# Hymba-style block: short convolution, RG-LRU, squared-ReLU MLP, RMS norms

A Trainium2 kernel in Tile, and a series of changes to it. Each change is traced through the code, then its result is given.

The kernel walks four blocks of 512 tokens; each runs the input projections, the gated LRU and short-conv branches, the output projection, and an MLP whose second matmul uses a seven-product Winograd scheme (`Quad`) for all but the last 512 rows of `w2`. The operands of the projection, gate and MLP matmuls are split into a rounded `hi` and a remainder `lo`, and three passes per product restore precision. Most SBUF temporaries share tag `t` (28 slots), the weights listed in `units` share tag `w` (14 slots), and PSUM tiles share tag `ps` (four tiles of two banks). Inside the MLP loop, `prepare` runs up to `LEAD` steps ahead of `multiply`, while the next block's `x` and `xT` tiles are loaded and normalized. Tile derives the waits from code order, and only the startup pins ScalarE, VectorE and TensorE to code order through `manual_schedule`.

## The reference

~~~python
import math
import jax, jax.numpy as jnp
from jax import lax
import numpy as np
D_MODEL = 1024
BATCH = 1
SEQ = 2048
DEPTH = 1
HEAD_DIM = 64
CONV_WIDTH = D_MODEL // 2
CONV_GROUPS = CONV_WIDTH // HEAD_DIM
CONV_K = 3
LRU_WIDTH = D_MODEL
LRU_HEADS = LRU_WIDTH // HEAD_DIM
LRU_CONV_K = 4
LRU_C = 8.0
MIX_WIDTH = CONV_WIDTH + LRU_WIDTH
IN_COLS = 3 * CONV_WIDTH + 2 * LRU_WIDTH
D_FF = 4 * D_MODEL
EPS = 1e-6
kernel_name = "hymba_style_shortconv_rglru_block"
def rmsnorm(x, g):
    xf = x.astype(jnp.float32)
    y = xf * lax.rsqrt(jnp.mean(xf * xf, axis=-1, keepdims=True) + EPS)
    return (y * g.astype(jnp.float32)).astype(x.dtype)
def causal_dwconv(x, w):
    k_len = w.shape[0]
    s = x.shape[1]
    xp = jnp.pad(x, ((0, 0), (k_len - 1, 0), (0, 0)))
    y = w[0] * xp[:, 0:s]
    for k in range(1, k_len):
        y = y + w[k] * xp[:, k:k + s]
    return y
def block_diag_linear(x, w, b):
    bt, s, _ = x.shape
    xh = x.reshape(bt, s, LRU_HEADS, HEAD_DIM)
    y = jnp.einsum('bshi,hij->bshj', xh, w).reshape(bt, s, LRU_WIDTH)
    return y + b
def rg_lru(x, w_a, b_a, w_x, b_x, lam):
    r = jax.nn.sigmoid(block_diag_linear(x, w_a, b_a).astype(jnp.float32))
    i = jax.nn.sigmoid(block_diag_linear(x, w_x, b_x).astype(jnp.float32))
    log_a = -LRU_C * r * jax.nn.softplus(-lam.astype(jnp.float32))
    a = jnp.exp(log_a)
    mult = jnp.sqrt(-jnp.expm1(2.0 * log_a))
    bx = mult * (i * x.astype(jnp.float32))
    def combine(lhs, rhs):
        a1, b1 = lhs
        a2, b2 = rhs
        return a1 * a2, a2 * b1 + b2
    _, h = lax.associative_scan(combine, (a, bx), axis=1)
    return h.astype(x.dtype)
def setup_inputs(seed: int = 0) -> dict:
    key = jax.random.key(seed)
    ks = jax.random.split(key, 20)
    L = DEPTH
    nrm = jax.random.normal
    x = nrm(ks[0], (BATCH, SEQ, D_MODEL), jnp.float32)
    norm_mix_g = 1.0 + 0.02 * nrm(ks[1], (L, D_MODEL), jnp.float32)
    w_in = nrm(ks[2], (L, D_MODEL, IN_COLS), jnp.float32) * D_MODEL ** -0.5
    conv_w = nrm(ks[3], (L, CONV_K, CONV_WIDTH), jnp.float32) * CONV_K ** -0.5
    rnn_conv_w = nrm(ks[4], (L, LRU_CONV_K, LRU_WIDTH), jnp.float32) * LRU_CONV_K ** -0.5
    rnn_conv_b = 0.01 * nrm(ks[5], (L, LRU_WIDTH), jnp.float32)
    w_a = nrm(ks[6], (L, LRU_HEADS, HEAD_DIM, HEAD_DIM), jnp.float32) * HEAD_DIM ** -0.5
    b_a = 0.01 * nrm(ks[7], (L, LRU_WIDTH), jnp.float32)
    w_x = nrm(ks[8], (L, LRU_HEADS, HEAD_DIM, HEAD_DIM), jnp.float32) * HEAD_DIM ** -0.5
    b_x = 0.01 * nrm(ks[9], (L, LRU_WIDTH), jnp.float32)
    a_c = jax.random.uniform(ks[10], (L, LRU_WIDTH), jnp.float32, 0.9, 0.999)
    s = a_c ** (1.0 / LRU_C)
    lru_lambda = jnp.log(s) - jnp.log1p(-s)
    g_norm_conv = 1.0 + 0.02 * nrm(ks[11], (L, CONV_WIDTH), jnp.float32)
    g_norm_rnn = 1.0 + 0.02 * nrm(ks[12], (L, LRU_WIDTH), jnp.float32)
    w_out = nrm(ks[13], (L, MIX_WIDTH, D_MODEL), jnp.float32) * MIX_WIDTH ** -0.5
    norm_mlp_g = 1.0 + 0.02 * nrm(ks[14], (L, D_MODEL), jnp.float32)
    w_mlp_in = nrm(ks[15], (L, D_MODEL, D_FF), jnp.float32) * D_MODEL ** -0.5
    w_mlp_out = nrm(ks[16], (L, D_FF, D_MODEL), jnp.float32) * D_FF ** -0.5
    final_norm_g = 1.0 + 0.02 * nrm(ks[17], (D_MODEL,), jnp.float32)
    return {"x": x, "norm_mix_g": norm_mix_g, "w_in": w_in, "conv_w": conv_w,
            "rnn_conv_w": rnn_conv_w, "rnn_conv_b": rnn_conv_b,
            "w_a": w_a, "b_a": b_a, "w_x": w_x, "b_x": b_x,
            "lru_lambda": lru_lambda, "g_norm_conv": g_norm_conv,
            "g_norm_rnn": g_norm_rnn, "w_out": w_out, "norm_mlp_g": norm_mlp_g,
            "w_mlp_in": w_mlp_in, "w_mlp_out": w_mlp_out,
            "final_norm_g": final_norm_g}
def reference(x, norm_mix_g, w_in, conv_w, rnn_conv_w, rnn_conv_b, w_a, b_a,
              w_x, b_x, lru_lambda, g_norm_conv, g_norm_rnn, w_out,
              norm_mlp_g, w_mlp_in, w_mlp_out, final_norm_g):
    split_pts = [CONV_WIDTH, 2 * CONV_WIDTH, 3 * CONV_WIDTH,
                 3 * CONV_WIDTH + LRU_WIDTH]
    for l in range(DEPTH):
        h = rmsnorm(x, norm_mix_g[l])
        u = jnp.einsum('bsd,dc->bsc', h, w_in[l])
        gate_b, gate_c, v, x_r, g = jnp.split(u, split_pts, axis=-1)
        y_conv = gate_b * causal_dwconv(gate_c * v, conv_w[l])
        xr = causal_dwconv(x_r, rnn_conv_w[l]) + rnn_conv_b[l]
        y_rnn = rg_lru(xr, w_a[l], b_a[l], w_x[l], b_x[l], lru_lambda[l])
        y_rnn = y_rnn * jax.nn.gelu(g)
        y = jnp.concatenate([rmsnorm(y_conv, g_norm_conv[l]),
                             rmsnorm(y_rnn, g_norm_rnn[l])], axis=-1)
        x = x + jnp.einsum('bsc,cd->bsd', y, w_out[l])
        h = rmsnorm(x, norm_mlp_g[l])
        z = jnp.square(jax.nn.relu(jnp.einsum('bsd,df->bsf', h, w_mlp_in[l])))
        x = x + jnp.einsum('bsf,fd->bsd', z, w_mlp_out[l])
    return rmsnorm(x, final_norm_g)
_drawn_inputs = setup_inputs
def setup_inputs(seed=0):
    import zlib
    import numpy as np
    out = dict(_drawn_inputs(seed))
    spreads = {}
    factors = {'b_a': 28.086,
     'b_x': 21.869,
     'g_norm_conv': 82.129,
     'g_norm_rnn': 62.939,
     'norm_mlp_g': 13.776,
     'final_norm_g': 23.358}
    for name, (base, spread) in spreads.items():
        noise = np.random.default_rng([zlib.crc32(name.encode()), seed]).standard_normal(out[name].shape)
        drawn = base * np.exp(spread * noise) if base else spread * noise
        out[name] = __import__('jax').numpy.asarray(drawn.astype(out[name].dtype))
    for name, factor in factors.items():
        out[name] = (out[name] * factor).astype(out[name].dtype)
    return out
~~~

## The kernel

This version passes the check below.

~~~python
from contextlib import ExitStack
import concourse.bass as bass
import concourse.tile as tile
from concourse import mybir
from concourse._compat import with_exitstack
from concourse.masks import make_identity
F32 = mybir.dt.float32
F32R = mybir.dt.float32r
AF = mybir.ActivationFunctionType
ALU = mybir.AluOpType
MUL, ADD, SUB, MAX = ALU.mult, ALU.add, ALU.subtract, ALU.max
P = 128
SEQ = 2048
D = 1024
KD = D // P
TB = 512
NB = SEQ // TB
NT = TB // P
NLRU = 8
NCONV = 4
COL_B, COL_C, COL_V, COL_X, COL_G = 0, 512, 1024, 1536, 2560
DFF = 4096
NS = DFF // 512
EPS = 1e-6
SLOTS = 42
WARM = 6
WSLOTS = 14
AHEAD = 2
OUT_AHEAD = 2
LEAD = 5
XLOAD = 12
XSQ = 13
XTLOAD = 13
XNORM = 15
ZPOOL = True
ROWS = [
    ("conv_w", 12),
    ("rnn_conv_w", 32),
    ("rnn_conv_b", 8),
    ("b_a", 8),
    ("b_x", 8),
    ("lru_lambda", 8),
    ("g_norm_conv", 4),
    ("g_norm_rnn", 8),
]
@with_exitstack
def block_kernel(
    ctx: ExitStack,
    tc: tile.TileContext,
    x,
    norm_mix_g,
    w_in,
    conv_w,
    rnn_conv_w,
    rnn_conv_b,
    w_a,
    b_a,
    w_x,
    b_x,
    lru_lambda,
    g_norm_conv,
    g_norm_rnn,
    w_out,
    norm_mlp_g,
    w_mlp_in,
    w_mlp_out,
    final_norm_g,
    x_t,
    out,
):
    nc = tc.nc
    V = nc.vector
    x = x[0]
    w_in = w_in[0]
    w_out = w_out[0]
    w1 = w_mlp_in[0]
    w2 = w_mlp_out[0]
    outf = out[0]
    cp = ctx.enter_context(tc.tile_pool(name="cp", bufs=1))
    hp = ctx.enter_context(tc.tile_pool(name="hp", bufs=2))
    tp = ctx.enter_context(tc.tile_pool(name="tp", bufs=SLOTS - WSLOTS))
    wp = ctx.enter_context(tc.tile_pool(name="wp", bufs=WSLOTS))
    sp = ctx.enter_context(tc.tile_pool(name="sp", bufs=4))
    psp = ctx.enter_context(
        tc.tile_pool(name="psp", bufs=4, space=bass.MemoryType.PSUM)
    )
    def temp(name, shape=(P, 2, TB), dt=F32):
        return tp.tile(list(shape), dt, tag="t", name=name)
    def wtile(name, shape, dt=F32):
        return wp.tile(list(shape), dt, tag="w", name=name)
    def psum(name, shape=(P, 2, TB)):
        return psp.tile(list(shape), F32, tag="ps", name=name)
    def small(name):
        return sp.tile([P, NT], F32, tag=name, name=name)
    def src_col(w, col):
        v = w[:, col : col + 256].rearrange("(k p) c -> p k c", p=P)
        return [v[:, 0:4, :], v[:, 4:8, :]], (P, 4, 256)
    def src_row(w, row):
        v = w[row : row + 256, :].rearrange("(j p) n -> p j n", p=P)
        return [v[:, 0:1, :], v[:, 1:2, :]], (P, 1, D)
    def src_quad(w, row):
        v = w[row : row + 512, :].rearrange("(h j p) n -> p h j n", p=P, j=2)
        return [
            v[:, i, :, 512 * c : 512 * c + 512] for i in range(2) for c in range(2)
        ], (P, 2, 512)
    units = []
    for b in range(NB):
        for pr in range(4):
            units.append(("x%d" % pr, src_col(w_in, COL_X + 256 * pr)))
            units.append(("g%d" % pr, src_col(w_in, COL_G + 256 * pr)))
        for pr in range(2):
            for nm, col in (("c", COL_C), ("v", COL_V), ("b", COL_B)):
                units.append((nm + str(pr), src_col(w_in, col + 256 * pr)))
        for pr in range(4):
            units.append(("oB%d" % pr, src_row(w_out, 512 + 256 * pr)))
        for pr in range(2):
            units.append(("oA%d" % pr, src_row(w_out, 256 * pr)))
        for g in range(2 * NS):
            units.append(("m%d" % g, src_col(w1, 256 * g)))
        for j in range(2):
            units.append(("r%d" % j, src_row(w2, DFF - 512 + 256 * j)))
    raws = {}
    splits = {}
    cursor = [0]
    def load_tiles(srcs, shape, name, new):
        tiles = []
        for s in srcs:
            r = new(name, shape)
            nc.sync.dma_start(r, s)
            tiles.append(r)
        return tiles
    def split_into(hi, lo, src, lo_engine=None):
        nc.scalar.copy(hi, src)
        (lo_engine or V).tensor_tensor(lo, src, hi.bitcast(F32), SUB)
    def load_unit(u):
        if u < len(units) and u not in raws and u not in splits:
            raws[u] = load_tiles(*units[u][1], "raw", wtile)
    def split_unit(u, lo_engine=None):
        if u >= len(units) or u in splits:
            return
        load_unit(u)
        shape = units[u][1][1]
        his, los = [], []
        for r in raws.pop(u):
            hi = wtile("w_hi", shape, F32R)
            lo = wtile("w_lo", shape, F32R)
            split_into(hi, lo, r, lo_engine)
            his.append(hi)
            los.append(lo)
        splits[u] = (his, los)
    def take(nm, ahead=AHEAD, lo_engine=None):
        u = cursor[0]
        assert units[u][0] == nm, (units[u][0], nm)
        cursor[0] += 1
        for v in range(u + 1, u + ahead + 1):
            load_unit(v)
        if ahead:
            load_unit(u + ahead + 1)
        for v in range(u + 1, u + ahead + 1):
            split_unit(v, lo_engine)
        return splits.pop(u)
    def passes(s, m):
        return [(s[0], m[0]), (s[0], m[1]), (s[1], m[0])]
    def mm_cols(ps, w, h, j, lo=0, hi=TB, ks=range(KD)):
        for k in ks:
            pl = passes(w, h)
            for i, (ws, hs) in enumerate(pl):
                nc.tensor.matmul(
                    ps[:, j, lo:hi],
                    ws[k // 4][:, k % 4, j * P : (j + 1) * P],
                    hs[:, k, lo:hi],
                    start=k == 0 and i == 0,
                    stop=k == KD - 1 and i == len(pl) - 1,
                )
    def col_unit(nm, h, ahead=AHEAD):
        w = take(nm, ahead)
        ps = psum("ps_" + nm[0])
        for ks in (range(4), range(4, KD)):
            for j in range(2):
                mm_cols(ps, w, h, j, ks=ks)
        return ps
    def mm_rows(ps, y, w, j, t, first, final):
        pl = passes(y, w)
        for i, (ys, ws) in enumerate(pl):
            for half in range(2):
                nc.tensor.matmul(
                    ps[:, half, :],
                    ys[:, j, t * P : (t + 1) * P],
                    ws[j][:, 0, half * 512 : (half + 1) * 512],
                    start=first and i == 0,
                    stop=final and i == len(pl) - 1,
                )
    ident = cp.tile([P, P], F32, name="ident")
    make_identity(nc, ident)
    ones = cp.tile([P, P], F32, name="ones")
    nc.gpsimd.memset(ones, 1.0)
    xt = {}
    xtt = {}
    def load_x(b, ths=(0, 1)):
        for th in ths:
            for dh in range(2):
                r = temp("x")
                r0 = b * TB + th * 256
                nc.sync.dma_start(
                    r,
                    x[r0 : r0 + 256, dh * 512 : dh * 512 + 512].rearrange(
                        "(t p) d -> p t d", p=P
                    ),
                )
                xt[b, th, dh] = r
    def load_xt(b, ths=None):
        for q in range(2 if ths else 4):
            r = temp("xT", (P, 4, 256) if ths else (P, 2, TB))
            if ths:
                th = ths[0]
                c0 = b * TB + th * 256
                src = x_t[q * 512 : q * 512 + 512, c0 : c0 + 256]
                xtt[b, q, th] = r
            else:
                src = x_t[q * 256 : q * 256 + 256, b * TB : b * TB + TB]
                xtt[b, q] = r
            nc.sync.dma_start(r, src.rearrange("(k p) s -> p k s", p=P))
    def x_half(b, t, dh):
        return xt[b, t // 2, dh][:, t % 2, :]
    def gain(src):
        g = temp("gain", (P, D))
        nc.sync.dma_start(g, src[None, :].broadcast_to([P, D]))
        return g
    def gate_tiles():
        raw = [temp("gate_raw", (P, NLRU, P)) for _ in range(2)]
        for r in raw:
            nc.gpsimd.memset(r, 0.0)
        return raw
    def load_gates(raw):
        res = []
        for src, r in zip((w_a, w_x), raw):
            sv = src[0].rearrange("(c e) i j -> e i c j", e=2)
            for e in range(2):
                nc.sync.dma_start(
                    r[64 * e : 64 * e + 64, :, 64 * e : 64 * e + 64], sv[e]
                )
            hi = temp("gate_hi", (P, NLRU, P), F32R)
            lo = temp("gate_lo", (P, NLRU, P), F32R)
            split_into(hi, lo, r, nc.gpsimd)
            res.append((hi, lo))
        return res
    g_row = temp("g_row", (KD, P))
    load_x(0, (0,))
    nc.sync.dma_start(g_row, norm_mix_g[0].rearrange("(k p) -> k p", p=P))
    load_xt(0, (0,))
    load_x(0, (1,))
    load_unit(0)
    load_xt(0, (1,))
    gate_raw = gate_tiles()
    load_unit(1)
    warm = cp.tile([P, 1], F32, name="warm")
    nc.scalar.activation(warm, ones[:, 0:1], AF.Sqrt)
    nrows = sum(n for _, n in ROWS)
    prow = temp("prow", (P, P))
    srcs = dict(
        conv_w=conv_w[0].rearrange("k (c q) -> (k c) q", q=P),
        rnn_conv_w=rnn_conv_w[0].rearrange("k (c q) -> (k c) q", q=P),
        rnn_conv_b=rnn_conv_b.rearrange("o (c q) -> (o c) q", q=P),
        b_a=b_a.rearrange("o (c q) -> (o c) q", q=P),
        b_x=b_x.rearrange("o (c q) -> (o c) q", q=P),
        lru_lambda=lru_lambda.rearrange("o (c q) -> (o c) q", q=P),
        g_norm_conv=g_norm_conv.rearrange("o (c q) -> (o c) q", q=P),
        g_norm_rnn=g_norm_rnn.rearrange("o (c q) -> (o c) q", q=P),
    )
    off = {}
    o = 0
    for nm, n in ROWS:
        nc.sync.dma_start(prow[o : o + n, :], srcs[nm])
        off[nm] = o
        o += n
    def rstd_of(dst, v, n):
        a = small("rs_a")[:, :n]
        s = small("rs_s")[:, :n]
        q = small("rs_q")[:, :n]
        V.tensor_scalar(a, v, 1.0 / D, EPS, MUL, ADD)
        root = nc.scalar.activation(s, a, AF.Sqrt)
        V.reciprocal(s, s)
        if n == 1:
            V.scalar_tensor_tensor(q, s, a, s, MUL, MUL)
        else:
            V.tensor_mul(q, s, s)
            V.tensor_mul(q, q, a)
        V.tensor_scalar(q, q, -0.5, 1.5, MUL, ADD)
        V.tensor_mul(dst, s, q)
        return root.ins
    junk = cp.tile([P, TB], F32, name="junk")
    HALF = [slice(0, 512), slice(512, D)]
    def norm_tile(b, t, g):
        ss = small("ss")
        rs = small("rs")[:, 0:1]
        xs = temp("xs")
        for i in range(2):
            nc.scalar.activation(
                xs[:, i, :], x_half(b, t, i), AF.Square, accum_out=ss[:, i : i + 1]
            )
        V.tensor_add(ss[:, 0:1], ss[:, 0:1], ss[:, 1:2])
        root = rstd_of(rs, ss[:, 0:1], 1)
        for i, sl in enumerate(HALF):
            V.scalar_tensor_tensor(xs[:, i, :], x_half(b, t, i), rs, g[:, sl], MUL, MUL)
        return xs, root
    def squares(b, ts):
        s2 = [small("s2_%d" % i)[:, : len(ts)] for i in range(2)]
        for i in range(2):
            for k, t in enumerate(ts):
                nc.scalar.activation(
                    junk, x_half(b, t, i), AF.Square, accum_out=s2[i][:, k : k + 1]
                )
        return s2
    def norm_rows(s2, n):
        rs = small("rs_x")[:, :n]
        V.tensor_add(s2[0], s2[0], s2[1])
        rstd_of(rs, s2[0], n)
        return rs
    def spread_rows(rs, n):
        diag = junk[:, : n * P].rearrange("p (n q) -> p n q", n=n)
        for k in range(n):
            V.tensor_scalar(diag[:, k, :], ident, rs[:, k : k + 1], None, MUL)
        ps = psum("bc", (P, n * P))
        nc.tensor.matmul(ps, ones, junk[:, : n * P], start=True, stop=True)
        return ps
    def scale_rows(r, k0, ps, n):
        for k in range(n):
            V.scalar_tensor_tensor(r[:, k, :], r[:, k, :], gmix[:, k0 + k : k0 + k + 1], ps, MUL, MUL)
    def new_h():
        return (
            hp.tile([P, KD, TB], F32R, tag="h", name="h_hi"),
            hp.tile([P, KD, TB], F32R, tag="h", name="h_lo"),
        )
    def to_h(xs, h, t, parts=1):
        ps = psum("tps", (P, KD, P))
        for k in range(KD):
            nc.tensor.transpose(ps[:, k, :], xs[:, k // 4, k % 4 * P : (k % 4 + 1) * P], ident)
        sl = slice(t * P, (t + 1) * P)
        w = KD // parts
        for i in range(parts):
            ks = slice(i * w, (i + 1) * w)
            hi = nc.scalar.copy(h[0][:, ks, sl], ps[:, ks, :])
            lo = V.tensor_sub(h[1][:, ks, sl], ps[:, ks, :], h[0][:, ks, sl].bitcast(F32))
        return hi.ins, lo.ins
    gmix = cp.tile([P, KD], F32, name="gmix")
    start_x = psum("start_x")
    with tc.manual_schedule(
        engines={nc.scalar.engine, nc.vector.engine, nc.tensor.engine}
    ):
        h = new_h()
        gps = psum("gps", (P, KD))
        nc.tensor.transpose(gps, g_row, ident[:KD, :KD])
        V.tensor_copy(gmix, gps)
        rs = norm_rows(squares(0, (0, 1)), 2)
        for _ in range(WARM):
            nc.tensor.matmul(start_x[:, 0, :P], ones, ones, start=True, stop=True)
        bc = spread_rows(rs, 2)
        for _ in range(WARM):
            nc.tensor.matmul(start_x[:, 0, :P], ones, ones, start=True, stop=True)
        sq = squares(0, (2, 3))
        def first(th, q, ns=range(3)):
            for n in ns:
                a, b = ((0, 0), (0, 1), (1, 0))[n]
                for j in range(2):
                    for k in range(4):
                        nc.tensor.matmul(
                            start_x[:, j, 256 * th : 256 * th + 256],
                            w[a][q][:, k, j * P : (j + 1) * P],
                            h[b][:, 4 * q + k, 256 * th : 256 * th + 256],
                            start=q == 0 and n == 0 and k == 0,
                            stop=q == 1 and n == 2 and k == 3,
                        )
        for th in range(2):
            sl = slice(256 * th, 256 * th + 256)
            r = [xtt[0, q, th] for q in range(2)]
            hi = [h[0][:, 4 * q : 4 * q + 4, sl] for q in range(2)]
            lo = [h[1][:, 4 * q : 4 * q + 4, sl] for q in range(2)]
            scale_rows(r[0], 0, bc, 4)
            nc.scalar.copy(hi[0], r[0])
            scale_rows(r[1], 4, bc, 4)
            if th == 0:
                rs = norm_rows(sq, 2)
                split_unit(0, nc.gpsimd)
                w = take("x0", ahead=0)
                first(0, 0, (0,))
                bc = spread_rows(rs, 2)
            last = nc.scalar.copy(hi[1], r[1])
            for q in range(2):
                V.tensor_tensor(lo[q], r[q], hi[q].bitcast(F32), SUB)
            first(th, 0, range(1 - th, 3))
            first(th, 1)
        split_unit(1)
    with tc.issue_after(last.ins):
        gates = load_gates(gate_raw)
    split_unit(2, nc.gpsimd)
    prm = cp.tile([P, nrows], F32, name="prm")
    pps = psum("pps", (P, P))
    nc.tensor.transpose(pps[:, :nrows], prow[:nrows, :], ident[:nrows, :nrows])
    V.tensor_copy(prm, pps[:, :nrows])
    def par(nm, i):
        return prm[:, off[nm] + i : off[nm] + i + 1]
    lam = prm[:, off["lru_lambda"] : off["lru_lambda"] + 8]
    L8 = [P, NLRU]
    l_neg = cp.tile(L8, F32, name="l_neg")
    l_abs = cp.tile(L8, F32, name="l_abs")
    l_u = cp.tile(L8, F32, name="l_u")
    l_d = cp.tile(L8, F32, name="l_d")
    l_w = cp.tile(L8, F32, name="l_w")
    l_w2 = cp.tile(L8, F32, name="l_w2")
    l_s = cp.tile(L8, F32, name="l_s")
    sp4 = cp.tile(L8, F32, name="sp4")
    sp8 = cp.tile(L8, F32, name="sp8")
    V.tensor_scalar(l_neg, lam, -1.0, 0.0, MUL, MAX)
    V.scalar_tensor_tensor(l_abs, l_neg, 2.0, lam, MUL, ADD)
    nc.scalar.activation(l_u, l_abs, AF.Exp, scale=-1.0)
    V.tensor_scalar(l_d, l_u, 2.0, None, ADD)
    V.reciprocal(l_d, l_d)
    V.tensor_mul(l_w, l_u, l_d)
    V.tensor_mul(l_w2, l_w, l_w)
    V.tensor_scalar(l_s, l_w2, 2.0 / 15, 2.0 / 13, MUL, ADD)
    for n in (11, 9, 7, 5, 3, 1):
        V.tensor_mul(l_s, l_s, l_w2)
        V.tensor_scalar(l_s, l_s, 2.0 / n, None, ADD)
    V.tensor_mul(l_s, l_s, l_w)
    V.tensor_add(l_s, l_s, l_neg)
    V.tensor_scalar(sp4, l_s, -4.0, None, MUL)
    V.tensor_scalar(sp8, l_s, -8.0, None, MUL)
    halo = cp.tile([P, NLRU, 3], F32, name="halo")
    haloc = cp.tile([P, NCONV, 2], F32, name="haloc")
    state = cp.tile([P, NLRU, 1], F32, name="state")
    nc.gpsimd.memset(halo, 0.0)
    nc.gpsimd.memset(haloc, 0.0)
    nc.gpsimd.memset(state, 0.0)
    def split_y(y, nm, c0):
        hi = temp("y_hi", dt=F32R)
        lo = temp("y_lo", dt=F32R)
        for j in range(2):
            g = par(nm, c0 + j)
            nc.scalar.activation(hi[:, j, :], y[:, j, :], AF.Copy, scale=g)
            V.scalar_tensor_tensor(
                lo[:, j, :], y[:, j, :], g, hi[:, j, :].bitcast(F32), MUL, SUB
            )
        return (hi, lo)
    def add_sq(acc, y, q):
        nc.gpsimd.tensor_tensor(q, y, y, MUL)
        if acc is None:
            return q
        nc.gpsimd.tensor_tensor(acc, acc, q, ADD)
        return acc
    def stats(acc, n, nm):
        nc.gpsimd.tensor_tensor(acc[:, 0, :], acc[:, 0, :], acc[:, 1, :], ADD)
        ps = psum("sps", (P, NT))
        for t in range(NT):
            nc.tensor.matmul(
                ps[:, t : t + 1],
                acc[:, 0, t * P : (t + 1) * P],
                ones[:, 0:1],
                start=True,
                stop=True,
            )
        ss = small("ys_" + nm)
        V.tensor_scalar(ss, ps, float(D) / n, None, MUL)
        r = small("yr_" + nm)
        rstd_of(r, ss, NT)
        return r
    def lru_conv(pr, h, first=False):
        c0 = 2 * pr
        psx = start_x if first else col_unit("x%d" % pr, h)
        xr_in = temp("xr_in", (P, 2, TB + 3))
        nc.scalar.copy(xr_in[:, :, 0:3], halo[:, c0 : c0 + 2, :])
        nc.scalar.copy(xr_in[:, :, 3:], psx)
        nc.gpsimd.tensor_copy(halo[:, c0 : c0 + 2, :], xr_in[:, :, TB : TB + 3])
        xr = temp("xr")
        for j in range(2):
            c = c0 + j
            V.tensor_scalar(
                xr[:, j, :],
                xr_in[:, j, 0:TB],
                par("rnn_conv_w", c),
                par("rnn_conv_b", c),
                MUL,
                ADD,
            )
            for k in range(1, 4):
                V.scalar_tensor_tensor(
                    xr[:, j, :],
                    xr_in[:, j, k : k + TB],
                    par("rnn_conv_w", 8 * k + c),
                    xr[:, j, :],
                    MUL,
                    ADD,
                )
        xr_hl = (temp("xr_hi", dt=F32R), temp("xr_lo", dt=F32R))
        split_into(*xr_hl, xr)
        return xr, xr_hl
    def lru_gelu(pr, h):
        psg = col_unit("g%d" % pr, h)
        g = temp("g")
        s = temp("s")
        nc.scalar.copy(g, psg)
        nc.scalar.activation(s, psg, AF.Square)
        V.tensor_scalar(s, s, 0.044715, 1.0, MUL, ADD)
        V.tensor_mul(s, s, g)
        return g, s
    def lru_scan(pr, xrs, gs, acc):
        c0 = 2 * pr
        xr, xr_hl = xrs
        g, s = gs
        r = temp("r")
        gi = temp("gi")
        for j in range(2):
            c = c0 + j
            pr_ = psum("psri")
            for half, wg in enumerate(gates):
                pl = passes(wg, xr_hl)
                for i, (ws, xsrc) in enumerate(pl):
                    nc.tensor.matmul(
                        pr_[:, half, :],
                        ws[:, c, :],
                        xsrc[:, j, :],
                        start=i == 0,
                        stop=i == len(pl) - 1,
                    )
            nc.scalar.activation(r[:, j, :], pr_[:, 0, :], AF.Sigmoid, bias=par("b_a", c))
            nc.scalar.activation(gi[:, j, :], pr_[:, 1, :], AF.Sigmoid, bias=par("b_x", c))
        nc.gpsimd.tensor_tensor(gi, gi, xr, MUL)
        v = temp("v")
        for j in range(2):
            c = c0 + j
            nc.scalar.activation(v[:, j, :], r[:, j, :], AF.Tanh, scale=sp4[:, c : c + 1])
        nc.scalar.activation(s, s, AF.Tanh, scale=0.7978845608028654)
        for j in range(2):
            c = c0 + j
            nc.scalar.activation(r[:, j, :], r[:, j, :], AF.Exp, scale=sp8[:, c : c + 1])
        V.scalar_tensor_tensor(v, r, 1.0, v, ADD, MUL)
        V.tensor_scalar(r, v, 1.0, None, ADD)
        V.scalar_tensor_tensor(v, v, 2.0, v, ADD, MUL)
        nc.scalar.activation(v, v, AF.Sqrt, scale=-1.0)
        V.tensor_mul(gi, gi, v)
        for j in range(2):
            c = c0 + j
            V.tensor_tensor_scan(
                v[:, j, :], r[:, j, :], gi[:, j, :], state[:, c, :], MUL, ADD
            )
        nc.gpsimd.tensor_copy(state[:, c0 : c0 + 2, :], v[:, :, TB - 1 : TB])
        V.scalar_tensor_tensor(s, s, 1.0, g, ADD, MUL)
        V.scalar_tensor_tensor(s, v, 0.5, s, MUL, MUL)
        return s, add_sq(acc, s, v)
    def conv_c(pr, h):
        psc = col_unit("c%d" % pr, h)
        gc = temp("gc")
        nc.scalar.copy(gc, psc)
        return gc
    def conv_v(pr, h, gc):
        c0 = 2 * pr
        psv = col_unit("v%d" % pr, h)
        cv = temp("cv", (P, 2, TB + 2))
        nc.scalar.copy(cv[:, :, 0:2], haloc[:, c0 : c0 + 2, :])
        V.tensor_mul(cv[:, :, 2:], psv, gc)
        nc.gpsimd.tensor_copy(haloc[:, c0 : c0 + 2, :], cv[:, :, TB : TB + 2])
        u = temp("u")
        for j in range(2):
            c = c0 + j
            V.tensor_scalar(u[:, j, :], cv[:, j, 0:TB], par("conv_w", c), None, MUL)
            for k in range(1, 3):
                V.scalar_tensor_tensor(
                    u[:, j, :],
                    cv[:, j, k : k + TB],
                    par("conv_w", 4 * k + c),
                    u[:, j, :],
                    MUL,
                    ADD,
                )
        return u, cv[:, :, 0:TB]
    def conv_b(pr, h, acc, uq):
        u, q = uq
        psb = col_unit("b%d" % pr, h)
        V.tensor_mul(u, psb, u)
        return u, add_sq(acc, u, q)
    class Quad:
        ORDER = (1, 7, 2, 5, 6, 3, 4)
        def __init__(self, sg):
            self.sg = sg
            self.zz = [None, None]
            self.ready = {}
        def load(self):
            raw = load_tiles(*src_quad(w2, 512 * self.sg), "w2", temp)
            self.b11, self.b12, self.b21, self.b22 = raw
        def lhs(self, i):
            za, zb = self.zz
            a11, a21 = za[:, :, 0:256], za[:, :, 256:512]
            if zb is not None:
                a12, a22 = zb[:, :, 0:256], zb[:, :, 256:512]
            tt = nc.gpsimd.tensor_tensor
            if i == 1:
                return a11
            if i == 2:
                return a12
            if i == 4:
                return a22
            if i == 7:
                self.s = temp("s23", (P, 2, 2, 256))
                tt(self.s[:, 0], a11, a21, SUB)
                return self.s[:, 0]
            if i == 5:
                tt(a21, a21, a22, ADD)
                return a21
            if i == 6:
                tt(self.s[:, 1], a21, a11, SUB)
                return self.s[:, 1]
            if i == 3:
                tt(a12, a12, self.s[:, 1], SUB)
                return a12
        def rhs(self, i):
            tt = nc.gpsimd.tensor_tensor
            if i == 1:
                return self.b11
            if i == 2:
                return self.b21
            if i == 3:
                return self.b22
            if i == 7:
                t3 = temp("t3")
                tt(t3, self.b22, self.b12, SUB)
                return t3
            if i == 5:
                tt(self.b12, self.b12, self.b11, SUB)
                return self.b12
            if i == 6:
                self.t2 = temp("t2")
                tt(self.t2, self.b22, self.b12, SUB)
                return self.t2
            if i == 4:
                tt(self.b21, self.b21, self.t2, SUB)
                return self.b21
        def prepare(self, i):
            z = temp("z_hl", (P, 2, 2, 256), F32R)
            split_into(z[:, 0], z[:, 1], self.lhs(i), nc.gpsimd if ZPOOL else V)
            hi = temp("w_hi", dt=F32R)
            lo = temp("w_lo", dt=F32R)
            split_into(hi, lo, self.rhs(i))
            self.ready[i] = ((z[:, 0], z[:, 1]), (hi, lo))
        def multiply(self, i, acc):
            z, w = self.ready.pop(i)
            ps = psum("pso")
            pl = passes(z, w)
            for t in range(2):
                for p in range(2):
                    for n, (zs, ws) in enumerate(pl):
                        nc.tensor.matmul(
                            ps[:, t, :],
                            zs[:, p, t * P : (t + 1) * P],
                            ws[:, p, :],
                            start=p == 0 and n == 0,
                            stop=p == 1 and n == len(pl) - 1,
                        )
            if i in (1, 5, 6, 7) and self.sg == 0:
                nc.scalar.copy(acc[i], ps)
            else:
                V.tensor_add(acc[i], ps, acc[i])
    def split_plain(zz):
        hi = temp("z_hi", dt=F32R)
        lo = temp("z_lo", dt=F32R)
        split_into(hi, lo, zz)
        return hi, lo
    def multiply_plain(zs, ws, b, t):
        ps = psum("pso")
        for f in range(2):
            for j in range(2):
                mm_rows(ps, zs[f], ws[f], j, t, f == 0 and j == 0, f == 1 and j == 1)
        for dh in range(2):
            xv = x_half(b, t, dh)
            V.tensor_add(xv, ps[:, dh], xv)
    def finish(b):
        gfin = gain(final_norm_g)
        q = nc.gpsimd if b + 1 < NB else nc.sync
        for t in range(NT):
            ss = small("ss")
            rs = small("rs")[:, 0:1]
            for i in range(2):
                nc.scalar.activation(
                    junk, x_half(b, t, i), AF.Square, accum_out=ss[:, i : i + 1]
                )
            V.tensor_add(ss[:, 0:1], ss[:, 0:1], ss[:, 1:2])
            rstd_of(rs, ss[:, 0:1], 1)
            r0 = b * TB + t * P
            for i, sl in enumerate(HALF):
                xv = x_half(b, t, i)
                V.scalar_tensor_tensor(xv, xv, rs, gfin[:, sl], MUL, MUL)
                q.dma_start(outf[r0 : r0 + P, sl], xv)
    for b in range(NB):
        accA = accB = None
        ysB, ysA = [None] * 4, [None] * 2
        xr = lru_conv(0, h, b == 0)
        for pr in range(4):
            gs = lru_gelu(pr, h)
            nxt = lru_conv(pr + 1, h) if pr < 3 else conv_c(0, h)
            ysB[pr], accB = lru_scan(pr, xr, gs, accB)
            xr = nxt
        load_x(b)
        u = conv_v(0, h, xr)
        ysA[0], accA = conv_b(0, h, accA, u)
        gc = conv_c(1, h)
        u = conv_v(1, h, gc)
        rB = stats(accB, D, "B")
        ysA[1], accA = conv_b(1, h, accA, u)
        po = [psum("po") for _ in range(NT)]
        for pr in range(4):
            w = take("oB%d" % pr, ahead=OUT_AHEAD)
            y = split_y(ysB[pr], "g_norm_rnn", 2 * pr)
            for t in range(NT):
                for j in range(2):
                    mm_rows(po[t], y, w, j, t, pr == 0 and j == 0, pr == 3 and j == 1)
        for t in range(NT):
            for dh in range(2):
                xv = x_half(b, t, dh)
                V.scalar_tensor_tensor(xv, po[t][:, dh], rB[:, t : t + 1], xv, MUL, ADD)
        rA = stats(accA, 512, "A")
        gmlp = gain(norm_mlp_g[0])
        po = [psum("po") for _ in range(NT)]
        ws = [take("oA0", ahead=2, lo_engine=nc.gpsimd), take("oA1", ahead=0)]
        ys = [split_y(ysA[pr], "g_norm_conv", 2 * pr) for pr in range(2)]
        h2 = new_h()
        xs = None
        for t in range(NT):
            for pr in range(2):
                for j in range(2):
                    mm_rows(po[t], ys[pr], ws[pr], j, t, pr == 0 and j == 0, pr == 1 and j == 1)
            for dh in range(2):
                xv = x_half(b, t, dh)
                V.scalar_tensor_tensor(xv, po[t][:, dh], rA[:, t : t + 1], xv, MUL, ADD)
            prev = xs
            xs, root = norm_tile(b, t, gmlp)
            if t:
                with tc.issue_after(root):
                    to_h(prev, h2, t - 1)
        quads = [Quad(sg) for sg in range(NS)]
        def square(g, ps):
            zz = temp("zz")
            nc.scalar.activation(zz, ps, AF.Relu)
            nc.scalar.activation(zz, zz, AF.Square)
            quads[g // 2].zz[g % 2] = zz
        quads[0].load()
        w = take("m0", ahead=0)
        ps = psum("psz")
        mm_cols(ps, w, h2, 0, 0, 256)
        mm_cols(ps, w, h2, 1, 0, 256, range(4))
        last_act, last_dve = to_h(xs, h2, NT - 1, 2)
        mm_cols(ps, w, h2, 1, 0, 256, range(4, KD))
        for j in range(2):
            mm_cols(ps, w, h2, j, 256, TB)
        c = cursor[0]
        with tc.issue_after(last_act), tc.issue_after(last_dve):
            split_unit(c)
            load_unit(c + 1)
        square(0, ps)
        acc = {1: temp("acc1"), 5: temp("acc5"), 6: temp("acc6"), 7: temp("acc7")}
        acc[2] = xt[b, 0, 0]
        acc[3] = xt[b, 0, 1]
        acc[4] = xt[b, 1, 0]
        seq = [("m", 1)]
        for sg in range(NS - 1):
            seq += [("m", 2 * sg + 2)] + [("p", sg, i) for i in Quad.ORDER[:4]]
            seq += [("m", 2 * sg + 3)] + [("p", sg, i) for i in Quad.ORDER[4:]]
        seq += [("t", t) for t in range(NT)]
        prods = [n for n, it in enumerate(seq) if it[0] == "p"]
        more = b + 1 < NB
        def x_to_h(q):
            ks = slice(2 * q, 2 * q + 2)
            split_into(h[0][:, ks], h[1][:, ks], xtt[b + 1, q])
        done = 0
        for n, it in enumerate(seq):
            while done < len(prods) and prods[done] <= n + LEAD:
                _, sg, i = seq[prods[done]]
                za, zb = quads[sg].zz
                if za is None or (zb is None and i not in (1, 7)):
                    break
                quads[sg].prepare(i)
                done += 1
                if i == 6 and sg + 2 < NS:
                    quads[sg + 1].load()
            if it[0] == "m":
                g = it[1]
                ps = col_unit("m%d" % g, h2, ahead=0)
                square(g, ps)
                c = cursor[0]
                split_unit(c)
                load_unit(c + 1)
                if more and g == XLOAD:
                    load_x(b + 1)
                if more and g == XSQ:
                    rs = norm_rows(squares(b + 1, range(NT)), NT)
                if more and g == XTLOAD:
                    load_xt(b + 1)
                if more and g == XNORM:
                    bc = spread_rows(rs, NT)
                    for q in range(4):
                        scale_rows(xtt[b + 1, q], 2 * q, bc, 2)
            elif it[0] == "p":
                _, sg, i = it
                quads[sg].multiply(i, acc)
                if sg == NS - 2:
                    if i == 6:
                        split_unit(cursor[0] + 1)
                        load_unit(cursor[0] + 2)
                        zl = [split_plain(zz) for zz in quads[NS - 1].zz]
                        if more:
                            h = new_h()
                            x_to_h(0)
                    if i == 3 and more:
                        x_to_h(1)
                    if i == 4:
                        if more:
                            x_to_h(2)
                        x11, x12 = xt[b, 0, 0], xt[b, 0, 1]
                        x21, x22 = xt[b, 1, 0], xt[b, 1, 1]
                        for dst, src in (
                            (x11, acc[1]),
                            (acc[6], acc[1]),
                            (acc[5], acc[6]),
                            (x12, acc[5]),
                            (x22, acc[5]),
                            (x22, acc[7]),
                            (acc[7], acc[6]),
                            (x21, acc[7]),
                        ):
                            nc.gpsimd.tensor_tensor(dst, dst, src, ADD)
            else:
                t = it[1]
                if t == 0:
                    wl = [take("r%d" % j, ahead=0) for j in range(2)]
                multiply_plain(zl, wl, b, t)
                if more and t == 0:
                    x_to_h(3)
                    split_unit(cursor[0])
                    load_unit(cursor[0] + 1)
                if more and t == 2:
                    split_unit(cursor[0] + 1)
                    gates = load_gates(gate_tiles())
        if more:
            finish(b)
    finish(NB - 1)
_INS = ["x", "norm_mix_g", "w_in", "conv_w", "rnn_conv_w", "rnn_conv_b", "w_a", "b_a",
        "w_x", "b_x", "lru_lambda", "g_norm_conv", "g_norm_rnn", "w_out", "norm_mlp_g",
        "w_mlp_in", "w_mlp_out", "final_norm_g"]
_OUTS = [((1, 2048, 1024), "float32")]
def kernel(**inputs):
    import numpy as _np
    import concourse.bacc as _bacc
    import concourse.tile as _tile
    from concourse import mybir as _mybir
    from concourse.bass_utils import run_bass_kernel_spmd as _run
    nc = _bacc.Bacc("TRN2", target_bir_lowering=False, num_devices=1)
    arrays, args = {}, []
    for name in _INS + ["x_t"]:
        a = inputs["x"][0].T if name == "x_t" else inputs[name]
        a = _np.ascontiguousarray(a)
        arrays[f"in_{name}_dram"] = a
        args.append(nc.dram_tensor(f"in_{name}_dram", a.shape, _mybir.dt.from_np(a.dtype), kind="ExternalInput").ap())
    for i, (shape, dtype) in enumerate(_OUTS):
        dt = _mybir.dt.from_np(_np.dtype(dtype))
        args.append(nc.dram_tensor(f"out_{i}_dram", shape, dt, kind="ExternalOutput").ap())
    with _tile.TileContext(nc) as tc:
        block_kernel(tc, *args)
    r = _run(nc, [arrays], core_ids=[0])
    return r.results[0]["out_0_dram"]
~~~

## The check

Each version is built for the chip and then run in the instruction-level simulator with its race detector on. The run must end, and the outputs must be finite and agree with the reference within bounds. A version can fail by a data race (a PSUM bank conflict among them), a semaphore race, a deadlock, NaN or inf, wrong values, a read of memory that it has not written, or a refusal by the build. The simulator fills memory that was never written with NaN and refuses most reads of bytes that still belong to an earlier tile. Tile gives a tile its slot at its first write; tiles of one tag take their slots in the order in which the code first writes them, while other ready work may be reordered; a deadlock over slots is found when the kernel is built.

## Change 1, to the kernel above

~~~diff
--- before.py
+++ after.py
@@ -23,15 +23,12 @@
 NS = DFF // 512
 EPS = 1e-6
 SLOTS = 42
-WARM = 6
 WSLOTS = 14
 AHEAD = 2
 OUT_AHEAD = 2
-LEAD = 5
-XLOAD = 12
-XSQ = 13
-XTLOAD = 13
-XNORM = 15
+LEAD = 6
+XLOAD = 13
+XNORM = 14
 ZPOOL = True
 ROWS = [
     ("conv_w", 12),
@@ -226,14 +223,11 @@
         g = temp("gain", (P, D))
         nc.sync.dma_start(g, src[None, :].broadcast_to([P, D]))
         return g
-    def gate_tiles():
-        raw = [temp("gate_raw", (P, NLRU, P)) for _ in range(2)]
-        for r in raw:
+    def load_gates():
+        res = []
+        for src in (w_a, w_x):
+            r = temp("gate_raw", (P, NLRU, P))
             nc.gpsimd.memset(r, 0.0)
-        return raw
-    def load_gates(raw):
-        res = []
-        for src, r in zip((w_a, w_x), raw):
             sv = src[0].rearrange("(c e) i j -> e i c j", e=2)
             for e in range(2):
                 nc.sync.dma_start(
@@ -248,10 +242,9 @@
     load_x(0, (0,))
     nc.sync.dma_start(g_row, norm_mix_g[0].rearrange("(k p) -> k p", p=P))
     load_xt(0, (0,))
+    load_unit(0)
     load_x(0, (1,))
-    load_unit(0)
     load_xt(0, (1,))
-    gate_raw = gate_tiles()
     load_unit(1)
     warm = cp.tile([P, 1], F32, name="warm")
     nc.scalar.activation(warm, ones[:, 0:1], AF.Sqrt)
@@ -303,25 +296,22 @@
         for i, sl in enumerate(HALF):
             V.scalar_tensor_tensor(xs[:, i, :], x_half(b, t, i), rs, g[:, sl], MUL, MUL)
         return xs, root
-    def squares(b, ts):
-        s2 = [small("s2_%d" % i)[:, : len(ts)] for i in range(2)]
+    def norm_rows(b, ts):
+        n = len(ts)
+        s2 = [small("s2_%d" % i)[:, :n] for i in range(2)]
+        rs = small("rs_x")[:, :n]
         for i in range(2):
             for k, t in enumerate(ts):
                 nc.scalar.activation(
                     junk, x_half(b, t, i), AF.Square, accum_out=s2[i][:, k : k + 1]
                 )
-        return s2
-    def norm_rows(s2, n):
-        rs = small("rs_x")[:, :n]
         V.tensor_add(s2[0], s2[0], s2[1])
         rstd_of(rs, s2[0], n)
-        return rs
-    def spread_rows(rs, n):
-        diag = junk[:, : n * P].rearrange("p (n q) -> p n q", n=n)
+        diag = temp("diag", (P, n, P))
         for k in range(n):
             V.tensor_scalar(diag[:, k, :], ident, rs[:, k : k + 1], None, MUL)
         ps = psum("bc", (P, n * P))
-        nc.tensor.matmul(ps, ones, junk[:, : n * P], start=True, stop=True)
+        nc.tensor.matmul(ps, ones, diag.rearrange("p n q -> p (n q)"), start=True, stop=True)
         return ps
     def scale_rows(r, k0, ps, n):
         for k in range(n):
@@ -351,47 +341,21 @@
         gps = psum("gps", (P, KD))
         nc.tensor.transpose(gps, g_row, ident[:KD, :KD])
         V.tensor_copy(gmix, gps)
-        rs = norm_rows(squares(0, (0, 1)), 2)
-        for _ in range(WARM):
-            nc.tensor.matmul(start_x[:, 0, :P], ones, ones, start=True, stop=True)
-        bc = spread_rows(rs, 2)
-        for _ in range(WARM):
-            nc.tensor.matmul(start_x[:, 0, :P], ones, ones, start=True, stop=True)
-        sq = squares(0, (2, 3))
-        def first(th, q, ns=range(3)):
-            for n in ns:
-                a, b = ((0, 0), (0, 1), (1, 0))[n]
-                for j in range(2):
-                    for k in range(4):
-                        nc.tensor.matmul(
-                            start_x[:, j, 256 * th : 256 * th + 256],
-                            w[a][q][:, k, j * P : (j + 1) * P],
-                            h[b][:, 4 * q + k, 256 * th : 256 * th + 256],
-                            start=q == 0 and n == 0 and k == 0,
-                            stop=q == 1 and n == 2 and k == 3,
-                        )
         for th in range(2):
             sl = slice(256 * th, 256 * th + 256)
-            r = [xtt[0, q, th] for q in range(2)]
-            hi = [h[0][:, 4 * q : 4 * q + 4, sl] for q in range(2)]
-            lo = [h[1][:, 4 * q : 4 * q + 4, sl] for q in range(2)]
-            scale_rows(r[0], 0, bc, 4)
-            nc.scalar.copy(hi[0], r[0])
-            scale_rows(r[1], 4, bc, 4)
+            bc = norm_rows(0, (2 * th, 2 * th + 1))
+            for q in range(2):
+                r = xtt[0, q, th]
+                ks = slice(4 * q, 4 * q + 4)
+                scale_rows(r, 4 * q, bc, 4)
+                split_into(h[0][:, ks, sl], h[1][:, ks, sl], r)
             if th == 0:
-                rs = norm_rows(sq, 2)
-                split_unit(0, nc.gpsimd)
+                split_unit(0)
                 w = take("x0", ahead=0)
-                first(0, 0, (0,))
-                bc = spread_rows(rs, 2)
-            last = nc.scalar.copy(hi[1], r[1])
-            for q in range(2):
-                V.tensor_tensor(lo[q], r[q], hi[q].bitcast(F32), SUB)
-            first(th, 0, range(1 - th, 3))
-            first(th, 1)
+            for j in range(2):
+                mm_cols(start_x, w, h, j, 256 * th, 256 * th + 256)
         split_unit(1)
-    with tc.issue_after(last.ins):
-        gates = load_gates(gate_raw)
+    gates = load_gates()
     split_unit(2, nc.gpsimd)
     prm = cp.tile([P, nrows], F32, name="prm")
     pps = psum("pps", (P, P))
@@ -788,12 +752,9 @@
                 load_unit(c + 1)
                 if more and g == XLOAD:
                     load_x(b + 1)
-                if more and g == XSQ:
-                    rs = norm_rows(squares(b + 1, range(NT)), NT)
-                if more and g == XTLOAD:
                     load_xt(b + 1)
                 if more and g == XNORM:
-                    bc = spread_rows(rs, NT)
+                    bc = norm_rows(b + 1, range(NT))
                     for q in range(4):
                         scale_rows(xtt[b + 1, q], 2 * q, bc, 2)
             elif it[0] == "p":
@@ -836,7 +797,7 @@
                     load_unit(cursor[0] + 1)
                 if more and t == 2:
                     split_unit(cursor[0] + 1)
-                    gates = load_gates(gate_tiles())
+                    gates = load_gates()
         if more:
             finish(b)
     finish(NB - 1)
~~~

The change merges `squares` and `spread_rows` into `norm_rows` with a `diag` tile, simplifies startup, drops `gate_tiles`, sets `LEAD` to 6, and loads `x` and `xT` together at `XLOAD` 13, normalizing at `XNORM` 14. Two things are to be checked: whether the 28 slots of tag `t` suffice, in first-write order, around `XLOAD` and `XNORM`, and whether the `mm_cols` groups in `start_x` preserve each other's finished columns.

With `LEAD = 6`, `prepare(5)` of `sg = 6` comes after the `xT` loads of g = 13 and before g = 14. It writes `z_hl`, `w_hi`, then `w_lo`. Ahead of that `w_lo` stand four `acc` tiles, four `x` of block b, four `xT`, three `w2`, `s23`, one `zz`, nine tiles of products 1, 7 and 2, and product 5's `z_hl` and `w_hi`: 4+4+4+3+1+1+9+2 = 28. The next block's `x` tiles and `za` are already released, since their last readers need no new slot.

The nine return only through `multiply`, whose `pso` has tag `ps`. Product 1's `pso` is first written after `bc` of `XNORM = 14`, and `bc` reads `diag`, a tag `t` tile written after `w_lo`. `xT` waits for `bc`; `w2`, `s23` and `zz` wait for later `prepare` calls; `acc` and `x` outlive them. So `w_lo` waits for `multiply`, that for `bc`, that for `diag`, and `diag` for `w_lo`.

In `start_x` each `j` owns a bank, and a `start` clears written bits, not data (the Trainium skill, "PSUM — Partial Sum Buffer"). Finished columns survive, but the schedule cannot complete.

Verdict: it deadlocks.

Result: the version deadlocked.

~~~text
DeadlockException: Deadlock detected!
Tile w_lo_3998 (needed by I-4001, InstTensorTensor from kernel.py::131) is waiting for a slot of tag 't' of pool 'tp' (bufs=28); all of that tag's slots are held by acc1_2148, acc5_2149, acc6_2150, acc7_2151, s23_3882, w2_3732, w2_3734, w2_3736, w_hi_3863, w_hi_3886, w_hi_3975, w_hi_3997, w_lo_3864, w_lo_3887, w_lo_3976, xT_3964, xT_3966, xT_3968, xT_3970, x_1122, x_1124, x_1126, x_1128, z_hl_3860, z_hl_3881, z_hl_3972, z_hl_3993, zz_3941.
Tile w_hi_4384 (needed by I-4386, InstTensorCopy from kernel.py::130) is waiting for a slot of tag 'w' of pool 'wp' (bufs=14); all of that tag's slots are held by raw_4299, raw_4301, w_hi_4092, w_hi_4096, w_hi_4265, w_hi_4269, w_hi_4291, w_hi_4295, w_lo_4093, w_lo_4097, w_lo_4266, w_lo_4270, w_lo_4292, w_lo_4296.
[cut]
~~~

## Change 2, to the kernel above

~~~diff
--- before.py
+++ after.py
@@ -23,14 +23,13 @@
 NS = DFF // 512
 EPS = 1e-6
 SLOTS = 42
-WARM = 6
 WSLOTS = 14
 AHEAD = 2
 OUT_AHEAD = 2
 LEAD = 5
 XLOAD = 12
 XSQ = 13
-XTLOAD = 13
+XTLOAD = 14
 XNORM = 15
 ZPOOL = True
 ROWS = [
@@ -226,14 +225,11 @@
         g = temp("gain", (P, D))
         nc.sync.dma_start(g, src[None, :].broadcast_to([P, D]))
         return g
-    def gate_tiles():
-        raw = [temp("gate_raw", (P, NLRU, P)) for _ in range(2)]
-        for r in raw:
+    def load_gates():
+        res = []
+        for src in (w_a, w_x):
+            r = temp("gate_raw", (P, NLRU, P))
             nc.gpsimd.memset(r, 0.0)
-        return raw
-    def load_gates(raw):
-        res = []
-        for src, r in zip((w_a, w_x), raw):
             sv = src[0].rearrange("(c e) i j -> e i c j", e=2)
             for e in range(2):
                 nc.sync.dma_start(
@@ -248,10 +244,9 @@
     load_x(0, (0,))
     nc.sync.dma_start(g_row, norm_mix_g[0].rearrange("(k p) -> k p", p=P))
     load_xt(0, (0,))
+    load_unit(0)
     load_x(0, (1,))
-    load_unit(0)
     load_xt(0, (1,))
-    gate_raw = gate_tiles()
     load_unit(1)
     warm = cp.tile([P, 1], F32, name="warm")
     nc.scalar.activation(warm, ones[:, 0:1], AF.Sqrt)
@@ -303,25 +298,24 @@
         for i, sl in enumerate(HALF):
             V.scalar_tensor_tensor(xs[:, i, :], x_half(b, t, i), rs, g[:, sl], MUL, MUL)
         return xs, root
-    def squares(b, ts):
-        s2 = [small("s2_%d" % i)[:, : len(ts)] for i in range(2)]
+    def norm_rows(b, ts):
+        n = len(ts)
+        s2 = [small("s2_%d" % i)[:, :n] for i in range(2)]
+        rs = small("rs_x")[:, :n]
         for i in range(2):
             for k, t in enumerate(ts):
                 nc.scalar.activation(
                     junk, x_half(b, t, i), AF.Square, accum_out=s2[i][:, k : k + 1]
                 )
-        return s2
-    def norm_rows(s2, n):
-        rs = small("rs_x")[:, :n]
         V.tensor_add(s2[0], s2[0], s2[1])
         rstd_of(rs, s2[0], n)
         return rs
     def spread_rows(rs, n):
-        diag = junk[:, : n * P].rearrange("p (n q) -> p n q", n=n)
+        diag = temp("diag", (P, n, P))
         for k in range(n):
             V.tensor_scalar(diag[:, k, :], ident, rs[:, k : k + 1], None, MUL)
         ps = psum("bc", (P, n * P))
-        nc.tensor.matmul(ps, ones, junk[:, : n * P], start=True, stop=True)
+        nc.tensor.matmul(ps, ones, diag.rearrange("p n q -> p (n q)"), start=True, stop=True)
         return ps
     def scale_rows(r, k0, ps, n):
         for k in range(n):
@@ -351,47 +345,21 @@
         gps = psum("gps", (P, KD))
         nc.tensor.transpose(gps, g_row, ident[:KD, :KD])
         V.tensor_copy(gmix, gps)
-        rs = norm_rows(squares(0, (0, 1)), 2)
-        for _ in range(WARM):
-            nc.tensor.matmul(start_x[:, 0, :P], ones, ones, start=True, stop=True)
-        bc = spread_rows(rs, 2)
-        for _ in range(WARM):
-            nc.tensor.matmul(start_x[:, 0, :P], ones, ones, start=True, stop=True)
-        sq = squares(0, (2, 3))
-        def first(th, q, ns=range(3)):
-            for n in ns:
-                a, b = ((0, 0), (0, 1), (1, 0))[n]
-                for j in range(2):
-                    for k in range(4):
-                        nc.tensor.matmul(
-                            start_x[:, j, 256 * th : 256 * th + 256],
-                            w[a][q][:, k, j * P : (j + 1) * P],
-                            h[b][:, 4 * q + k, 256 * th : 256 * th + 256],
-                            start=q == 0 and n == 0 and k == 0,
-                            stop=q == 1 and n == 2 and k == 3,
-                        )
         for th in range(2):
             sl = slice(256 * th, 256 * th + 256)
-            r = [xtt[0, q, th] for q in range(2)]
-            hi = [h[0][:, 4 * q : 4 * q + 4, sl] for q in range(2)]
-            lo = [h[1][:, 4 * q : 4 * q + 4, sl] for q in range(2)]
-            scale_rows(r[0], 0, bc, 4)
-            nc.scalar.copy(hi[0], r[0])
-            scale_rows(r[1], 4, bc, 4)
+            bc = spread_rows(norm_rows(0, (2 * th, 2 * th + 1)), 2)
+            for q in range(2):
+                r = xtt[0, q, th]
+                ks = slice(4 * q, 4 * q + 4)
+                scale_rows(r, 4 * q, bc, 4)
+                split_into(h[0][:, ks, sl], h[1][:, ks, sl], r)
             if th == 0:
-                rs = norm_rows(sq, 2)
-                split_unit(0, nc.gpsimd)
+                split_unit(0)
                 w = take("x0", ahead=0)
-                first(0, 0, (0,))
-                bc = spread_rows(rs, 2)
-            last = nc.scalar.copy(hi[1], r[1])
-            for q in range(2):
-                V.tensor_tensor(lo[q], r[q], hi[q].bitcast(F32), SUB)
-            first(th, 0, range(1 - th, 3))
-            first(th, 1)
+            for j in range(2):
+                mm_cols(start_x, w, h, j, 256 * th, 256 * th + 256)
         split_unit(1)
-    with tc.issue_after(last.ins):
-        gates = load_gates(gate_raw)
+    gates = load_gates()
     split_unit(2, nc.gpsimd)
     prm = cp.tile([P, nrows], F32, name="prm")
     pps = psum("pps", (P, P))
@@ -789,7 +757,7 @@
                 if more and g == XLOAD:
                     load_x(b + 1)
                 if more and g == XSQ:
-                    rs = norm_rows(squares(b + 1, range(NT)), NT)
+                    rs = norm_rows(b + 1, range(NT))
                 if more and g == XTLOAD:
                     load_xt(b + 1)
                 if more and g == XNORM:
@@ -836,7 +804,7 @@
                     load_unit(cursor[0] + 1)
                 if more and t == 2:
                     split_unit(cursor[0] + 1)
-                    gates = load_gates(gate_tiles())
+                    gates = load_gates()
         if more:
             finish(b)
     finish(NB - 1)
~~~

The change simplifies the startup block, folds `squares` into `norm_rows` and `gate_tiles` into `load_gates`, gives `spread_rows` a `diag` tile from `temp`, and moves `XTLOAD` to 14. Two things are to be checked: whether every tag `t` tile written around `XTLOAD` and `XNORM`, `diag` included, gets a slot without waiting on later work, and whether `start_x` keeps its first 256 columns per bank through the second half's matmuls.

Before `square` at g = 14, tag `t` holds at most four `acc` tiles, four `x` of block b, two `zz`, three `w2`, `s23` and twelve tiles of products 1, 7, 2 and 5 of `sg = 6`: 26 of 28. The new `zz` and the first `xT` fill it. The other three `xT` need only the next four `multiply` calls, whose `pso` tiles directly follow the PSUM tile of g = 14; `bc` lies beyond them, at g = 15. Twelve slots return.

At g = 12 the `x` loads meet the same 26 plus a `zz`, and four `multiply` calls of `sg = 5` free twelve; `norm_rows` at g = 13 then releases `x` without a slot. At g = 15, `acc`, `x`, `xT`, two `zz` and nine tiles of products 6, 3 and 4 make 23. `diag` is the 24th, so `bc` can precede product 6's `pso`.

Each `j` of `start_x` is one 2 KiB bank. All 24 matmuls of its first half precede the second half's `start`, which clears bits and keeps data (the Trainium skill, "PSUM — Partial Sum Buffer"). Columns 0:256 stay until `lru_conv` copies them.

Verdict: it passes the check.

Result: the version passed the check.

## Change 3, on top of change 2

~~~diff
--- before.py
+++ after.py
@@ -311,11 +311,11 @@
         rstd_of(rs, s2[0], n)
         return rs
     def spread_rows(rs, n):
-        diag = temp("diag", (P, n, P))
+        diag = junk[:, : n * P].rearrange("p (n q) -> p n q", n=n)
         for k in range(n):
             V.tensor_scalar(diag[:, k, :], ident, rs[:, k : k + 1], None, MUL)
         ps = psum("bc", (P, n * P))
-        nc.tensor.matmul(ps, ones, diag.rearrange("p n q -> p (n q)"), start=True, stop=True)
+        nc.tensor.matmul(ps, ones, junk[:, : n * P], start=True, stop=True)
         return ps
     def scale_rows(r, k0, ps, n):
         for k in range(n):
~~~

The change makes `spread_rows` build its diagonal blocks in the shared `junk` buffer and multiply from there, instead of taking a `diag` tile from `temp`. Two things are to be checked: whether every `AF.Square` write to `junk` is ordered against the diagonal writes and the matmul that reads them, and whether the tag `t` slots still free in time for the tiles first written around `XNORM`.

`junk` is one tile of 512 columns. ScalarE's `AF.Square` writes all of it, VectorE writes the diagonal blocks, and TensorE reads `junk[:, : n * P]`. The sums leave through `accum_out`, so no instruction needs the squares themselves. At startup the order is squares, two blocks in columns 0:256, matmul, then the squares of the second half, which overwrite `junk` only after that matmul has read it. Each wait points to an earlier line, so the pinned engine order has no circle. In the block loop, `norm_rows` at g = 13 precedes `spread_rows` at g = 15, and `finish(b)` squares come after; Tile orders these overlapping accesses.

On slots, `bc` now needs no tag `t` tile. At g = 14, at most 26 are held and `zz` and one `xT` fill the 28; the next four `multiply` calls need only PSUM and return twelve. At g = 15 there remain four `acc`, four `x`, four `xT`, two `zz` and nine tiles of products 6, 3 and 4: 23. `bc` is written, `scale_rows` reads it, and product 6's `pso` follows.

Verdict: it passes the check.

Result: the version passed the check.

## Change 4, to the kernel above

~~~diff
--- before.py
+++ after.py
@@ -23,10 +23,11 @@
 NS = DFF // 512
 EPS = 1e-6
 SLOTS = 42
-WARM = 6
+WARM = (0, 0)
 WSLOTS = 14
 AHEAD = 2
 OUT_AHEAD = 2
+WARM = (0, 0)
 LEAD = 5
 XLOAD = 12
 XSQ = 13
@@ -244,14 +245,14 @@
             split_into(hi, lo, r, nc.gpsimd)
             res.append((hi, lo))
         return res
+    gate_raw = gate_tiles()
     g_row = temp("g_row", (KD, P))
     load_x(0, (0,))
     nc.sync.dma_start(g_row, norm_mix_g[0].rearrange("(k p) -> k p", p=P))
     load_xt(0, (0,))
+    load_unit(0)
     load_x(0, (1,))
-    load_unit(0)
     load_xt(0, (1,))
-    gate_raw = gate_tiles()
     load_unit(1)
     warm = cp.tile([P, 1], F32, name="warm")
     nc.scalar.activation(warm, ones[:, 0:1], AF.Sqrt)
@@ -303,16 +304,15 @@
         for i, sl in enumerate(HALF):
             V.scalar_tensor_tensor(xs[:, i, :], x_half(b, t, i), rs, g[:, sl], MUL, MUL)
         return xs, root
-    def squares(b, ts):
-        s2 = [small("s2_%d" % i)[:, : len(ts)] for i in range(2)]
+    def norm_rows(b, ts):
+        n = len(ts)
+        s2 = [small("s2_%d" % i)[:, :n] for i in range(2)]
+        rs = small("rs_x")[:, :n]
         for i in range(2):
             for k, t in enumerate(ts):
                 nc.scalar.activation(
                     junk, x_half(b, t, i), AF.Square, accum_out=s2[i][:, k : k + 1]
                 )
-        return s2
-    def norm_rows(s2, n):
-        rs = small("rs_x")[:, :n]
         V.tensor_add(s2[0], s2[0], s2[1])
         rstd_of(rs, s2[0], n)
         return rs
@@ -351,44 +351,45 @@
         gps = psum("gps", (P, KD))
         nc.tensor.transpose(gps, g_row, ident[:KD, :KD])
         V.tensor_copy(gmix, gps)
-        rs = norm_rows(squares(0, (0, 1)), 2)
-        for _ in range(WARM):
-            nc.tensor.matmul(start_x[:, 0, :P], ones, ones, start=True, stop=True)
-        bc = spread_rows(rs, 2)
-        for _ in range(WARM):
-            nc.tensor.matmul(start_x[:, 0, :P], ones, ones, start=True, stop=True)
-        sq = squares(0, (2, 3))
-        def first(th, q, ns=range(3)):
-            for n in ns:
-                a, b = ((0, 0), (0, 1), (1, 0))[n]
+        rs0 = norm_rows(0, (0, 1))
+        split_unit(0, nc.gpsimd)
+        w = take("x0", ahead=0)
+        def first(th, q, sl, order):
+            for n, (a, b) in enumerate(order):
                 for j in range(2):
                     for k in range(4):
                         nc.tensor.matmul(
-                            start_x[:, j, 256 * th : 256 * th + 256],
+                            start_x[:, j, sl],
                             w[a][q][:, k, j * P : (j + 1) * P],
-                            h[b][:, 4 * q + k, 256 * th : 256 * th + 256],
+                            h[b][:, 4 * q + k, sl],
                             start=q == 0 and n == 0 and k == 0,
                             stop=q == 1 and n == 2 and k == 3,
                         )
         for th in range(2):
             sl = slice(256 * th, 256 * th + 256)
+            if th == 0:
+                for _ in range(WARM[0]):
+                    nc.tensor.matmul(start_x[:, 0, :P], ones, ones, start=True, stop=True)
+                bc = spread_rows(rs0, 2)
+                for _ in range(WARM[1]):
+                    nc.tensor.matmul(start_x[:, 0, :P], ones, ones, start=True, stop=True)
             r = [xtt[0, q, th] for q in range(2)]
-            hi = [h[0][:, 4 * q : 4 * q + 4, sl] for q in range(2)]
-            lo = [h[1][:, 4 * q : 4 * q + 4, sl] for q in range(2)]
+            ks = [slice(0, 4), slice(4, 8)]
+            hi = [h[0][:, k, sl] for k in ks]
+            lo = [h[1][:, k, sl] for k in ks]
             scale_rows(r[0], 0, bc, 4)
             nc.scalar.copy(hi[0], r[0])
             scale_rows(r[1], 4, bc, 4)
-            if th == 0:
-                rs = norm_rows(sq, 2)
-                split_unit(0, nc.gpsimd)
-                w = take("x0", ahead=0)
-                first(0, 0, (0,))
-                bc = spread_rows(rs, 2)
             last = nc.scalar.copy(hi[1], r[1])
             for q in range(2):
                 V.tensor_tensor(lo[q], r[q], hi[q].bitcast(F32), SUB)
-            first(th, 0, range(1 - th, 3))
-            first(th, 1)
+            if th == 0:
+                rs1 = norm_rows(0, (2, 3))
+            order = ((0, 0), (1, 0), (0, 1))
+            first(th, 0, sl, order)
+            if th == 0:
+                bc = spread_rows(rs1, 2)
+            first(th, 1, sl, order)
         split_unit(1)
     with tc.issue_after(last.ins):
         gates = load_gates(gate_raw)
@@ -789,7 +790,7 @@
                 if more and g == XLOAD:
                     load_x(b + 1)
                 if more and g == XSQ:
-                    rs = norm_rows(squares(b + 1, range(NT)), NT)
+                    rs = norm_rows(b + 1, range(NT))
                 if more and g == XTLOAD:
                     load_xt(b + 1)
                 if more and g == XNORM:
~~~

The change reorders startup: `gate_tiles` runs first, `WARM` becomes a pair of zeros, unit 0 is loaded and split earlier, and `first` takes a pass order with the second `spread_rows` between its two calls. Two things are to be checked: whether `junk` holds the second diagonal until its matmul reads it without a cyclic wait under `manual_schedule`, and whether `first` sets `start` and `stop` correctly for each `start_x` region.

The first `spread_rows` writes `junk[:, :256]` and its matmul reads it. `norm_rows(0, (2, 3))` comes later in code, so its squares overwrite `junk` after that read. The second diagonal then follows on VectorE, behind the additions and root that produce `rs1`, and its matmul stands on TensorE between `first(th, 0, sl, order)` and `first(th, 1, sl, order)`. The next writer of `junk` is the square step at g = 13. On the pinned engines, squares wait for an earlier matmul, the diagonal for earlier squares, and the matmul for the earlier diagonal; no wait points forward.

Both entries of `WARM` are 0, so only `first` writes `start_x`. For each `th` and `j` it issues 12 matmuls with q = 0 and 12 with q = 1; `start` falls on the first, `stop` on the last. The three pairs of `order` are hi·hi, lo·hi and hi·lo. Each `j` has its own bank, and `bc` is a different PSUM tile. The second half's `start` clears bits, not data (the Trainium skill, "PSUM — Partial Sum Buffer"), so the finished 256 columns remain.

Verdict: it passes the check.

Result: the version passed the check.

## Change 5, on top of change 2

~~~diff
--- before.py
+++ after.py
@@ -26,11 +26,11 @@
 WSLOTS = 14
 AHEAD = 2
 OUT_AHEAD = 2
-LEAD = 5
-XLOAD = 12
+LEAD = 6
+XLOAD = 13
 XSQ = 13
-XTLOAD = 14
-XNORM = 15
+XTLOAD = 13
+XNORM = 14
 ZPOOL = True
 ROWS = [
     ("conv_w", 12),
~~~

The change raises `LEAD` from 5 to 6, moves `XLOAD` to 13 and `XTLOAD` to 13 beside `XSQ`, and moves `XNORM` to 14. Two things are to be checked: whether the tag `t` slots cover the `x`, `xT` and `diag` tiles together with what `prepare` and `load` hold, without a circular wait, and whether `norm_rows` at `XSQ` and `scale_rows` at `XNORM` use the next block's loaded tiles.

With `LEAD = 6`, `prepare` of products 1, 7, 2 and 5 of `sg = 6` still all comes before g = 14, while `XTLOAD = 13` puts four `xT` tiles between products 7 and 2. When product 5 comes to write `w_lo`, tag `t` carries 8 tiles of `acc` and `x`, 4 `xT`, 3 `w2`, `s23`, one `zz`, 9 tiles of products 1, 7 and 2, and product 5's `z_hl` and `w_hi`: 28. The next block's `x` tiles have already left after their squares, and `za` after the subtraction in `lhs(6)`, which needs no new slot.

Product 1's `multiply` would free three, but its `pso` follows `bc` in tag `ps`, because `XNORM = 14` places `spread_rows` ahead of it. `bc` multiplies `diag`, which takes a tag `t` slot after `w_lo`. The `xT` tiles need `bc` for `scale_rows`, and `w2`, `s23` and `zz` need tiles of later `prepare` calls. The circle is `w_lo`, `multiply`, `bc`, `diag`, `w_lo`.

For the data, g = 13 runs `load_x(b + 1)`, `norm_rows`, then `load_xt(b + 1)`, and g = 14 scales `xtt[b + 1, q]` with that `rs`. Those are the right tiles, but the schedule stops on slots.

Verdict: it deadlocks.

Result: the version deadlocked.

~~~text
DeadlockException: Deadlock detected!
Tile w_lo_4020 (needed by I-4023, InstTensorTensor from kernel.py::133) is waiting for a slot of tag 't' of pool 'tp' (bufs=28); all of that tag's slots are held by acc1_2148, acc5_2149, acc6_2150, acc7_2151, s23_3882, w2_3732, w2_3734, w2_3736, w_hi_3863, w_hi_3886, w_hi_3997, w_hi_4019, w_lo_3864, w_lo_3887, w_lo_3998, xT_3986, xT_3988, xT_3990, xT_3992, x_1122, x_1124, x_1126, x_1128, z_hl_3860, z_hl_3881, z_hl_3994, z_hl_4015, zz_3941.
Tile w_hi_4384 (needed by I-4386, InstTensorCopy from kernel.py::132) is waiting for a slot of tag 'w' of pool 'wp' (bufs=14); all of that tag's slots are held by raw_4299, raw_4301, w_hi_4114, w_hi_4118, w_hi_4265, w_hi_4269, w_hi_4291, w_hi_4295, w_lo_4115, w_lo_4119, w_lo_4266, w_lo_4270, w_lo_4292, w_lo_4296.
[cut]
~~~
